# A change to a kernel

A Trainium2 kernel in Tile. Each change is traced through the code before it is run; then its result is given, and at the end why.

## The inputs

From the reference program:

~~~python
D_MODEL = 1024
BATCH = 1
SEQ = 1024
DEPTH = 2
GRID_W = 64
CTX_LEN = 256
N_EVEN = (DEPTH + 1) // 2
N_ODD = DEPTH // 2
EPS = 1e-6
ROPE_HEAD_DIM = 64
ROPE_FREQS = ROPE_HEAD_DIM // 4
ROPE_BASE = 10000.0
SC_WIDTH = D_MODEL // 2
DA_HEADS = 4
DA_HEAD_DIM = ROPE_HEAD_DIM
DA_V_DIM = 2 * DA_HEAD_DIM
DA_QK_WIDTH = DA_HEADS * 2 * DA_HEAD_DIM
DA_WIDTH = DA_HEADS * DA_V_DIM
Q_BLOCK = 128
EVEN_SPLITS = (SC_WIDTH, 2 * SC_WIDTH, 3 * SC_WIDTH, 3 * SC_WIDTH + DA_QK_WIDTH, 3 * SC_WIDTH + 2 * DA_QK_WIDTH)
EVEN_IN = 3 * SC_WIDTH + 2 * DA_QK_WIDTH + DA_WIDTH
EVEN_OUT = SC_WIDTH + DA_WIDTH
POOL_WINDOWS = (2, 4, 8, 16)
POOL_RADII = tuple(w // 2 for w in POOL_WINDOWS)
POOL_GROUPS = 4
POOL_WIDTH = D_MODEL // 2
POOL_GROUP_DIM = POOL_WIDTH // POOL_GROUPS
RET_HEADS = 4
RET_QK_DIM = ROPE_HEAD_DIM
RET_V_DIM = 2 * RET_QK_DIM
RET_QK_WIDTH = RET_HEADS * RET_QK_DIM
RET_WIDTH = RET_HEADS * RET_V_DIM
RET_CHUNK = 128
ODD_OUT = POOL_WIDTH + RET_WIDTH
~~~

The reference program's inputs, by name, type and shape:

~~~text
x: float32 [1, 1024, 1024]
c: float32 [1, 1024]
ctx: float32 [1, 256, 1024]
c_ctx: float32 [1024]
mod_w: float32 [2, 1024, 6144]
mod_b: float32 [2, 6144]
norm1_g: float32 [2, 1024]
norm2_g: float32 [2, 1024]
ev_w_in: float32 [1, 1024, 3072]
ev_w_out: float32 [1, 1024, 1024]
sc_conv_w: float32 [1, 3, 512]
da_q_norm: float32 [1, 64]
da_k_norm: float32 [1, 64]
da_lq1: float32 [1, 64]
da_lk1: float32 [1, 64]
da_lq2: float32 [1, 64]
da_lk2: float32 [1, 64]
da_subln_g: float32 [1, 128]
od_w_in: float32 [1, 1024, 2048]
od_w_out: float32 [1, 1024, 1024]
pool_w: float32 [1, 4, 128, 128]
pool_scale: float32 [1, 512]
ret_decay_f: float32 [1, 4]
ret_decay_b: float32 [1, 4]
ret_gn_g: float32 [1, 128]
ffn_w_up: float32 [2, 1024, 5632]
ffn_conv_w: float32 [2, 3, 2816]
ffn_conv_b: float32 [2, 2816]
ffn_w_down: float32 [2, 2816, 1024]
~~~

## The kernel

This version passes the check below. Parts that the changes do not touch are left out, as marked.

~~~python
from contextlib import ExitStack, nullcontext
from functools import partial
import numpy as np
import concourse.bass as bass
import concourse.tile as tile
from concourse import mybir
F32 = mybir.dt.float32
F32R = mybir.dt.float32r
AF = mybir.ActivationFunctionType
ALU = mybir.AluOpType
AX = mybir.AxisListType
PSUM = bass.MemoryType.PSUM
DRAM = bass.MemoryType.DRAM
P = 128
D = 1024
SEQ = 1024
CTX = 256
TOT = SEQ + CTX
GRID_W = 64
FF = 2816
NF = FF // P
EPS = 1e-6
LAM0 = 0.2
RC = 256
_VECS = [("n1g0", 8), ("n2g0", 8), ("n1g1", 8), ("n2g1", 8), ("modb0", 48), ("modb1", 48), ("scw", 12),
         ("fcw0", 66), ("fcw1", 66), ("fcb0", 22), ("fcb1", 22), ("subg", 1), ("gng", 1), ("psc", 4),
         ("dcol", 4), ("drep", 8)]
VOFF = {}
_o = 0
for _n, _c in _VECS:
    VOFF[_n] = (_o, _c)
    _o += _c
NV = _o
PLAIN = 2
PRE = 3
FEAT = (("g", 0), ("p", 3), ("g", 1), ("p", 2), ("g", 2), ("p", 1), ("p", 0), ("g", 3))
RFILL = [2, 3, 4, 5, 5, 6, 7, 7, 8, 9, 9, 10, 11, 12, 13, 14, 15, 15, 16]
GAHEAD = 3
XLOAD = (1, 2, 3, 4, 6, 8, 10, 12)
NORM0 = (67, 70)
DOWN = ((1, 0, 0), (5, 1, 4), (6, 1, 0), (3, 1, 0), (7, 1, 4), (2, 0, 0), (4, 0, 4))
MODT = 4
MOD0 = "VTVVTVVTVTVVTVVT"
class Pool:
    def __init__(self, pool, tags):
        self.pool, self.tags = pool, tags
    def tile(self, shape, dt, tag=None, name=None, bufs=None):
        tag, bufs = self.tags.get(tag, (tag, bufs))
        return self.pool.tile(shape, dt, tag=tag, name=name, bufs=bufs)
def drain(gen):
    for _ in gen:
        pass
def pace(gen, i, n, total):
    for _ in range((i + 1) * total // n - i * total // n):
        next(gen, None)
def weave(*gens):
    live = [[g, n, 0] for g, n in gens]
    while live:
        e = min(live, key=lambda e: (e[2] + 0.5) / e[1])
        if next(e[0], StopIteration) is StopIteration:
            live.remove(e)
        e[2] += 1
class WStream:
    def __init__(self, nc, pool, units, ahead):
        self.nc, self.pool, self.units, self.ahead = nc, pool, units, ahead
        self.out, self.emitted, self.i = [], 0, 0
    def load(self, u, raw=None):
        if raw is None:
            raw = self.pool.tile([P, 1024], F32, tag="wr", name="wr", bufs=2)
        o = raw if len(u.shape) == 2 else raw.rearrange("p (a b) -> p a b", a=u.shape[1])
        self.last = self.nc.sync.dma_start(o, u)
        return raw
    def split(self, raw, eng):
        n = raw.shape[1]
        hi = self.pool.tile([P, 1024], F32R, tag="wh", name="wh", bufs=5)[:, :n]
        self.nc.scalar.copy(hi, raw)
        lo = self.pool.tile([P, 1024], F32R, tag="wl", name="wl", bufs=5)[:, :n]
        eng.tensor_tensor(lo, raw, hi.bitcast(F32), op=ALU.subtract)
        return hi, lo
    def _emit(self):
        nc, u = self.nc, self.units[self.emitted]
        if callable(u):
            self.out.append(u())
        else:
            self.out.append(self.split(self.load(u), nc.vector))
        self.emitted += 1
    def prefetch(self):
        while self.emitted < min(len(self.units), self.i + 1 + self.ahead):
            self._emit()
    def get(self):
        self.prefetch()
        r = self.out[self.i]
        self.out[self.i] = None
        self.i += 1
        return r
class Net:
    def __init__(self, nc, tc, ctx, I, O):
        self.nc, self.tc, self.ctx, self.I, self.O = nc, tc, ctx, I, O
        self.const = ctx.enter_context(tc.tile_pool(name="const", bufs=1))
        self.ring = ctx.enter_context(tc.tile_pool(name="ring", bufs=2))
        self.tmp = Pool(ctx.enter_context(tc.tile_pool(name="tmp", bufs=1)), {"t2k": ("t2k", 4)})
        self.dram = ctx.enter_context(tc.tile_pool(name="dram", bufs=1, space=DRAM))
        c = self.const
        self.ccol = c.tile([P, 8, 2], F32, name="ccol")
        nc.sync.dma_start(self.ccol, I["ccol"])
        self.vec = c.tile([P, NV], F32, name="vec")
        nc.scalar.dma_start(self.vec, I["vec"])
        self.ident = c.tile([P, P], F32, name="ident")
        nc.scalar.dma_start(self.ident, I["ident"])
        self.ones = c.tile([P, 1], F32, name="ones")
        nc.vector.memset(self.ones, 1.0)
        self.mhalf = c.tile([P, 8], F32, name="mhalf")
        nc.vector.memset(self.mhalf, -0.5)
        dt = lambda n, s: self.dram.tile(s, F32, name=n)
# ... lines 115 to 123 left out
        self.v2D = dt("v2D", [TOT, 512])
        self.sgD = dt("sgD", [512, SEQ])
        self.pvD = dt("pvD", [512, SEQ])
        self.mix2 = dt("mix2", [D, SEQ])
# ... lines 128 to 141 left out
    def ffn_plan(G):
        plan, due = [], None
        for f0 in range(0, NF, G):
            n = min(G, NF - f0)
            for f in range(f0, f0 + n):
                plan.append(("u", f, 1))
                if due is not None:
                    plan.append(due)
                    due = None
            due = ("d", f0, n)
        return plan + [due]
    def _ffn_units(self, units, L, G):
        up, dn = self.I[f"w_up{L}"], self.I[f"w_dn{L}"]
        for kind, f, n in self.ffn_plan(G):
            units.extend([up[f, 0], up[f, 1]] if kind == "u" else [dn[f + j] for j in range(n)])
    def _lat_units(self, units, L):
        up, dn = self.I[f"w_up{L}"], self.I[f"w_dn{L}"]
        units.extend([up[f, i] for f in range(PLAIN) for i in range(2)])
        first = range(PLAIN, PLAIN + PRE)
        units.extend([partial(self.up_unit, up, f, 0) for f in first])
        units.extend([partial(self.up_unit, up, f, i, i == 1) for f in first for i in range(1, 4)])
        units.extend([partial(self.up_unit, up, f, i) for f in range(PLAIN + PRE, NF) for i in range(4)])
        units.extend([partial(self.down_unit, dn, p, f) for p, _, _ in DOWN for f in range(0, NF // 2, 2)])
    def v(self, name, i=0, n=1):
        o = VOFF[name][0] + i
        return self.vec[:, o:o + n]
    def mm3(self, out, L, R, first, last, chained=False):
        mm = partial(self.nc.tensor.matmul, skip_group_check=True) if chained else self.nc.tensor.matmul
        mm(out, L[0], R[0], start=first, stop=False)
        mm(out, L[0], R[1], start=False, stop=False)
        self.last_mm = mm(out, L[1], R[0], start=False, stop=last)
    def gemm(self, out, W, hs, T, rot=0):
        hs = hs[rot:] + hs[:rot]
        wh = W[0].rearrange("p (k m) -> p k m", k=8)
        wl = W[1].rearrange("p (k m) -> p k m", k=8)
        for k in range(8):
            self.mm3(out, (wh[:, k, :], wl[:, k, :]), (hs[k][:, 0, :T], hs[k][:, 1, :T]), k == 0, k == 7)
    def gemm_tok(self, out, W, hs, o):
        for k in range(8):
            wh, wl = (a.rearrange("p (k n) -> p k n", k=2)[:, k % 2, :] for a in W[k // 2])
            self.mm3(out, (hs[k][:, 0, o:o + P], hs[k][:, 1, o:o + P]), (wh, wl), k == 0, k == 7)
    def mod_start(self, hp, psA, first):
        nc, tc, I = self.nc, self.tc, self.I
        c = self.const
        self.silc = c.tile([P, 8, 2], F32, name="silc")
        nc.scalar.activation(self.silc, self.ccol, AF.Silu)
        self.modA = c.tile([P, 16, 2], F32, name="modA")
        self.modB = c.tile([P, 32, 2], F32, name="modB")
        self.modC = c.tile([P, 48, 4], F32, name="modC")
        self.modD = c.tile([P, 16, 4], F32, name="modD")
        gs = c.tile([P, 8, 2], F32, name="gsA")
        self.gs = {(0, 1, v): gs[:, :, v] for v in range(2)}
        self.last_mm = None
        crow = self.crow = self.bgp.tile([P, 2, 1024], F32, name="crow")
        for v in range(2):
            for h in range(2):
                rb = psA.tile([P, 512], F32, tag="tp", name="crb")
# ... lines 199 to 203 left out
        with tc.tile_pool(name="ms", bufs=1) as ms:
            nt = 0
            for i in range(16):
                k, mt = i // 2, i // 2 + i % 2 * 8
                w = hp.tile([P, 1024], F32, tag="h", name="msw")
                e = MOD0[i]
                if e == "T":
                    nc.sync.dma_start(w, I["mod0k"][nt])
                    nt += 1
                    ps = psA.tile([P, 512], F32, tag="tp", name="msps")[:, :2]
# ... lines 214 to 229 left out
    def matvec(self, w, nv, dst, pool):
        for v in range(nv):
            j = pool.tile([P, 1024], F32, tag="mbj", name="mbj", bufs=1)
            self.nc.vector.scalar_tensor_tensor(j, in0=w, scalar=1.0, in1=self.crow[:, v, :], op0=ALU.mult,
                                                op1=ALU.mult, accum_out=dst(v))
    def gscale(self, gname, sc):
        t = self.const.tile([P, 8], F32, name=f"gs{len(self.gs)}")
        self.nc.vector.scalar_tensor_tensor(t, in0=sc, scalar=1.0, in1=self.v(gname, 0, 8), op0=ALU.add, op1=ALU.mult)
        return t
    def mod_rest0(self):
        nc, I, bgp = self.nc, self.I, self.bgw
        for mt in range(32):
            w = bgp.tile([P, 1024], F32, tag="mbw", name="mbw", bufs=2)
            with self.tc.issue_after(self.ws.last.ins):
                nc.sync.dma_start(w, I["mod0T"][16 + mt])
            self.matvec(w, 2, lambda v: self.modB[:, mt, v:v + 1], bgp)
            yield
        mb = self.v("modb0", 16, 32)
        nc.vector.tensor_tensor(self.modB, self.modB, mb.unsqueeze(2).broadcast_to([P, 32, 2]), op=ALU.add)
        for v in range(2):
            self.gs[(0, 2, v)] = self.gscale("n2g0", self.modB[:, 16:24, v])
# ... lines 251 to 280 left out
    def mod_piece(self, w, c, d):
        self.nc.vector.scalar_tensor_tensor(w, in0=w, scalar=1.0, in1=c, op0=ALU.mult, op1=ALU.mult, accum_out=d)
    def rstd(self, st, n, scale, bias, tmp):
        nc = self.nc
        vv = tmp.tile([P, 8], F32, tag="sm", name="vv", bufs=8)[:, :n]
        nc.vector.tensor_scalar(vv, st, scale, bias, op0=ALU.mult, op1=ALU.add)
        r = tmp.tile([P, 8], F32, tag="sm", name="rr", bufs=8)[:, :n]
        self.last_pow = nc.gpsimd.tensor_tensor(r, vv, self.mhalf[:, :n], op=ALU.pow)
        return r
    def in_order(self):
        return self.tc.issue_after(self.last_mm.ins) if self.last_mm else nullcontext()
    def colsum(self, st, sq, n):
        with self.in_order():
            for j in range(n):
                self.nc.tensor.matmul(st[:, j:j + 1], sq[:, j * P:(j + 1) * P], self.ones, start=True, stop=True)
    def bcast(self, rb, r, n):
        with self.in_order():
            for j in range(n):
                self.nc.tensor.transpose(rb[:, j * P:(j + 1) * P], r[:, j:j + 1].broadcast_to([P, P]), self.ident)
    def norm(self, xk, T, gs, sh, alloc, tmp, ps, hs, fast=False, keep=None, late=False, on_pe=False):
# ... lines 301 to 303 left out
        if on_pe:
            st = ps.tile([P, 512], F32, tag="st", name="st", bufs=1)
        for k in range(8):
            s = tmp.tile([P, 512], F32, tag="t2k", name="sq")[:, :T]
            nc.scalar.activation(s, xk(k), AF.Square)
            if on_pe:
                for j in range(n):
                    nc.tensor.matmul(st[:, j:j + 1], s[:, j * P:(j + 1) * P], self.ones, start=k == j == 0, stop=k == 7,
                                     skip_group_check=True)
                continue
# ... lines 314 to 318 left out
        if not on_pe:
# ... lines 320 to 322 left out
            st = ps.tile([P, 512], F32, tag="st", name="st", bufs=1)
            self.colsum(st, acc[0], n)
        r = self.rstd(st[:, :n], n, 1.0 / D, EPS, tmp)
        yield
        gs = gs() if callable(gs) else gs
        rb = ps.tile([P, 512], F32, tag="tp", name="rb")
        self.bcast(rb, r, n)
        for k in range(8):
            t = keep(k) if keep else tmp.tile([P, 512], F32, tag="t2k", name="nt")[:, :T]
# ... lines 332 to 343 left out
    def rope(self, src, A, B, tmp):
        nc = self.nc
        m1 = tmp.tile([P, 512], F32, tag="qr", name="m1")
# ... lines 347 to 349 left out
        m2 = tmp.tile([P, 512], F32, tag="t2k", name="m2")
# ... lines 351 to 356 left out
    def rope_tabs(self, qp):
        nc, I = self.nc, self.I
        cosF = qp.tile([P, 8, 64], F32, name="cosF")
        sinS = qp.tile([P, 8, 64], F32, name="sinS")
        nc.scalar.dma_start(cosF, I["cosF"])
        nc.scalar.dma_start(sinS, I["sinS"])
        return cosF, sinS
    def ev_in(self):
        nc, tc, I = self.nc, self.tc, self.I
        with ExitStack() as s0:
            hp = s0.enter_context(tc.tile_pool(name="hp", bufs=16, reuse_waits="tile"))
            self.bgp = s0.enter_context(tc.tile_pool(name="bgp", bufs=1, reuse_waits="tile"))
            ps = s0.enter_context(tc.tile_pool(name="psA", bufs=2, space=PSUM, reuse_waits="tile"))
            alloc = lambda: hp.tile([P, 2, 512], F32R, tag="h", name="h")
            allocc = lambda: hp.tile([P, 2, CTX], F32R, tag="hc", name="hc", bufs=8)
            hs = {c: [] for c in range(3)}
            chunks = ((2, 256, 1), (0, 512, 0), (1, 512, 0))
            with tc.tile_pool(name="xp", bufs=4, reuse_waits="tile") as xp:
                tl, nm = {}, {}
                def load(c, T):
                    src = I["ctxT"] if c == 2 else I["xT"][c]
                    tl[c] = []
                    for q in range(4):
                        t = xp.tile([P, 2, 512], F32, tag="xr", name="xr", bufs=8)
                        nc.sync.dma_start(t[:, :, :T], src[:, q * 2:(q + 1) * 2, :])
                        tl[c].append(t)
# ... lines 383 to 399 left out
            self.bgw = s0.enter_context(tc.tile_pool(name="bgw", bufs=1, reuse_waits="tile"))
            with tc.tile_pool(name="qkp", bufs=1, reuse_waits="tile") as qp:
                self.ev_qkv(qp, ps, hs)
            with tc.tile_pool(name="gp", bufs=1, reuse_waits="tile") as gp:
                weave((self.ev_gates(gp, ps, hs), 36), (self.mod_rest0(), 32), (self.att_ctx(gp, ps), 30))
    def ev_qkv(self, qp, ps, hs):
        nc, I = self.nc, self.I
        cosF, sinS = self.rope_tabs(qp)
        qkg = qp.tile([P, 4, 64], F32, name="qkg")
# ... lines 409 to 411 left out
        for n, i in (("q", 0), ("k", 2)):
            A = qp.tile([P, 8, 64], F32, name=f"A{n}")
            B = qp.tile([P, 8, 64], F32, name=f"B{n}")
# ... lines 415 to 419 left out
        for proj in ("v", "k", "q"):
            W = [self.ws.get() for _ in range(4)]
            for tt in (8, 9, 0, 1, 2, 3, 4, 5, 6, 7):
                c, o = (2, (tt - 8) * P) if tt >= 8 else (tt // 4, (tt % 4) * P)
                pt = ps.tile([P, 512], F32, tag="mm", name="pt", bufs=5)
                self.gemm_tok(pt, W, hs[c], o)
                if len(late) > 1 or (late and proj == "v"):
                    late.pop(0)()
                if proj == "v":
                    vt = tmp.tile([P, 512], F32, tag="t2k", name="vt")
# ... lines 430 to 437 left out
    def qk_post(self, pt, AB, gain, tt, tmp):
        nc = self.nc
        g3 = lambda a: a.rearrange("p (g d) -> p g d", g=8)
        sq = tmp.tile([P, 512], F32, tag="t2k", name="qsq")
        nc.scalar.activation(sq, pt, AF.Square)
        ss = tmp.tile([P, 8], F32, tag="sm", name="ss", bufs=8)
        nc.vector.tensor_reduce(ss, g3(sq), axis=AX.X, op=ALU.add)
        r = self.rstd(ss, 8, 1.0 / 64, EPS, tmp)
        qn = tmp.tile([P, 512], F32, tag="t2k", name="qn")
        nc.vector.tensor_tensor(g3(qn), g3(pt), r.unsqueeze(2).broadcast_to([P, 8, 64]), op=ALU.mult)
        if tt < 8:
            return self.rope(qn, AB[0][:, tt, :], AB[1][:, tt, :], tmp)
        qr = tmp.tile([P, 512], F32, tag="qr", name="qr")
        nc.vector.tensor_tensor(g3(qr), g3(qn), gain.unsqueeze(1).broadcast_to([P, 8, 64]), op=ALU.mult)
        return qr
    def to_rows(self, qr, dst, tt, tmp, ps, scale=None):
        nc = self.nc
        tp = ps.tile([P, 512], F32, tag="tp", name="tpq")
        for j in range(4):
            nc.tensor.transpose(tp[:, j * P:(j + 1) * P], qr[:, j * P:(j + 1) * P], self.ident)
        to = tmp.tile([P, 512], F32, tag="t2k", name="to")
        if scale is None:
            nc.scalar.copy(to, tp)
        else:
            nc.scalar.mul(to, tp, scale)
        nc.sync.dma_start(dst[:, :, tt * P:(tt + 1) * P], to.rearrange("p (h t) -> p h t", h=4))
    CH = ((2, 256, SEQ), (0, 512, 0), (1, 512, 512))
    def ev_gates(self, gp, ps, hs):
        nc = self.nc
        for i in range(4):
            cs = gp.tile([P, TOT], F32, tag="cs", name="cs", bufs=1)
            W = self.ws.get()
            for c, T, o in self.CH:
                pt = ps.tile([P, 512], F32, tag="mm", name="pc", bufs=5)
# ... lines 472 to 474 left out
            u = gp.tile([P, TOT + 4], F32, tag="u", name="u", bufs=1)
            for z in (0, SEQ + 1, SEQ + 2, TOT + 3):
                nc.gpsimd.memset(u[:, z:z + 1], 0.0)
            W = self.ws.get()
            for c, T, o in self.CH:
                pt = ps.tile([P, 512], F32, tag="mm", name="px", bufs=5)
# ... lines 481 to 484 left out
            cv = gp.tile([P, TOT], F32, tag="cv", name="cv", bufs=1)
# ... lines 486 to 491 left out
            W = self.ws.get()
            for c, T, o in self.CH:
                pt = ps.tile([P, 512], F32, tag="mm", name="pb", bufs=5)
# ... lines 495 to 500 left out
    def att_ctx(self, gp, ps):
        self.att_small(gp)
        yield
        pp = Pool(ps, {"S": ("st", 1), "w": ("tp", 2)})
        ap = Pool(gp, {t: (t, 1) for t in ("kraw", "k0", "k1", "vh", "vl", "qraw", "qa0", "qa1", "qb0", "qb1", "s1", "osq",
                                          "osb", "p0", "p1", "pth", "ptl", "e1", "r1")})
# ... lines 507 to 519 left out
    def att_small(self, pool):
        nc, c = self.nc, self.const
        lq = pool.tile([P, 4, 64], F32, name="lq", tag="lq", bufs=1)
        nc.scalar.dma_start(lq, self.I["lqk"])
        le = c.tile([P, 2], F32, name="le")
# ... lines 525 to 528 left out
        self.nlam = c.tile([P, 1], F32, name="nlam")
        nc.vector.tensor_tensor(self.nlam, le[:, 1:2], le[:, 0:1], op=ALU.subtract)
        nc.vector.tensor_scalar(self.nlam, self.nlam, LAM0, None, op0=ALU.subtract)
        self.subg = c.tile([P, 1], F32, name="subg8")
# ... lines 533 to 562 left out
    def att_head(self, ap, h, t0, N):
        nc = self.nc
        K = []
        n = N // P
        for m in range(2):
            raw = ap.tile([P, N], F32, tag="kraw", name="kraw")
            for d in range(2):
                nc.sync.dma_start(raw[d * 64:(d + 1) * 64, :], self.kT[m * 64:(m + 1) * 64, h, t0:t0 + N])
            kt = ap.tile([P, N], F32R, tag=f"k{m}", name=f"k{m}")
# ... lines 572 to 574 left out
        raw = ap.tile([P, N], F32, tag="kraw", name="vraw")
        nc.sync.dma_start(raw.rearrange("p (t v) -> p t v", t=n),
                          self.vD[t0:t0 + N, h * P:(h + 1) * P].rearrange("(t p) v -> p t v", p=P))
        vh = ap.tile([P, N], F32R, tag="vh", name="vh")
        nc.scalar.copy(vh, raw)
        vl = ap.tile([P, N], F32R, tag="vl", name="vl")
        nc.vector.tensor_tensor(vl, raw, vh.bitcast(F32), op=ALU.subtract)
        return K, vh, vl
    def out_proj(self, xk, T, o, v, src, alloc, tmp, ps, gate):
        nc = self.nc
        tiles = []
        for k in range(8):
            raw = tmp.tile([P, 512], F32, tag="t2k", name="mraw")[:, :T]
# ... lines 588 to 593 left out
        for m in range(8):
            W = self.ws.get()
            pt = ps.tile([P, 512], F32, tag="mm", name="po")
# ... lines 597 to 599 left out
    def conv_silu(self, L, f, a, t, N, silu=True):
        nc = self.nc
        w = [self.v(f"fcw{L}", i * NF + f) for i in range(3)]
        nc.scalar.activation(t, a[:, 1:N + 1], AF.Identity, bias=self.v(f"fcb{L}", f), scale=w[1])
        nc.vector.scalar_tensor_tensor(t, in0=a[:, 0:N], scalar=w[0], in1=t, op0=ALU.mult, op1=ALU.add)
        nc.vector.scalar_tensor_tensor(t, in0=a[:, 2:N + 2], scalar=w[2], in1=t, op0=ALU.mult, op1=ALU.add)
        if silu:
            nc.scalar.activation(t, t, AF.Silu)
    def ffn(self, L, xk, N, hs, G, alloc, big, ps, gate):
        nc = self.nc
        g = {}
        def up(f):
            W = self.ws.get()
            a = big.tile([P, N + 2], F32, tag="a", name="a")
            nc.gpsimd.memset(a[:, 0:1], 0.0)
            nc.gpsimd.memset(a[:, N + 1:N + 2], 0.0)
            pt = ps.tile([P, 512], F32, tag="mm", name="pab")
            self.gemm(pt[:, :N], W, hs, N, 4)
            W = self.ws.get()
            self.gemm(pt[:, N:2 * N], W, hs, N)
            nc.scalar.copy(a[:, 1:N + 1], pt[:, :N])
            b = big.tile([P, N], F32, tag="b", name="b")
            nc.scalar.mul(b, pt[:, N:2 * N], 0.5)
            t = big.tile([P, N], F32, tag="cv", name="fcv")
            self.conv_silu(L, f, a, t, N, False)
            e = big.tile([P, N], F32, tag="e", name="e")
# ... lines 626 to 631 left out
        def down(f0, n):
            W = [self.ws.get() for _ in range(n)]
            for m0 in range(0, 8, 2):
                pt = ps.tile([P, 512], F32, tag="mm", name="pd")
# ... lines 636 to 651 left out
    def up_unit(self, up, f, i, again=False):
# ... lines 653 to 658 left out
        if i == 1:
            r1 = self.r1 = self.rw.tile([P, 2048], F32, tag="r1", name="r1")
# ... lines 661 to 664 left out
        if i == 2:
            s34 = self.rw.tile([P, 1024], F32, tag="s34", name="s34")
# ... lines 667 to 669 left out
    def prod(self, out, W, half, B, new=True):
        for k in range(4):
            ks = slice((half * 4 + k) * P, (half * 4 + k + 1) * P)
            self.mm3(out, (W[0][:, ks], W[1][:, ks]), (B[k][:, 0, :], B[k][:, 1, :]), new and k == 0, k == 3, True)
    def up_plain(self, L, hs, nm, big, ps):
        nc = self.nc
        W, pt, a = {}, {}, {}
        for n, (f, c, i) in enumerate((f, c, i) for c in range(2) for f in range(2) for i in range(2)):
            if c == 0:
                W[f, i] = self.ws.get()
            pt[f, c, i] = ps.tile([P, 512], F32, tag="mm", name="pu")
            self.gemm(pt[f, c, i], W[f, i], hs[c], 512, 4 - 4 * i)
            if n == 0:
                drain(nm)
            if i and (c or f == 0):
                if f not in a:
                    a[f] = self.a_tile(big)
# ... lines 687 to 689 left out
            if i and c:
                t = big.tile([P, SEQ], F32, tag="cv", name="fcv", bufs=2)
# ... lines 692 to 696 left out
    def a_tile(self, big):
        a = big.tile([P, SEQ + 2], F32, tag="a", name="a", bufs=1)
        self.nc.gpsimd.memset(a[:, 0:1], 0.0)
        self.nc.gpsimd.memset(a[:, SEQ + 1:SEQ + 2], 0.0)
        return a
    def up_sums(self, hs, alloc):
        nc = self.nc
        T = {i: [None] * 4 for i in (1, 2, 3, 4)}
        def split(i, k, w):
            t = T[i][k] = alloc[i]()
            nc.scalar.copy(t[:, 0, :], w)
            V.tensor_tensor(t[:, 1, :], w, t.bitcast(F32)[:, 0, :], op=ALU.subtract)
        V = nc.vector
        w12, w22 = [hs[2](k) for k in range(4)], [hs[2](k + 4) for k in range(4)]
        b11, b21 = ([t.bitcast(F32) for t in hs[0][i:i + 4]] for i in (0, 4))
        for k in range(4):
            w3 = self.tmp.tile([P, 512], F32, tag="t2k", name="w3")
# ... lines 714 to 720 left out
        for k in range(4):
            w4 = self.tmp.tile([P, 512], F32, tag="t2k", name="w4")
# ... lines 723 to 726 left out
    def up_pre(self, hs, ps):
        W = self.ws.get()
        pt = []
        for half, B in ((0, hs[0][:4]), (1, hs[0][4:])):
            pt.append(ps.tile([P, 512], F32, tag="mm", name="P0"))
            self.prod(pt[-1], W, half, B)
        return pt
    def up_pair(self, L, f, hs, T, big, ps, pre=None):
        nc = self.nc
        B11, B21, B22 = hs[0][:4], hs[0][4:], hs[1][4:]
        t2k = lambda n: self.tmp.tile([P, 512], F32, tag="t2k", name=n)
        u = lambda n: big.tile([P, 512], F32, tag="u", name=n, bufs=3)
        a = self.a_tile(big)
        t = big.tile([P, SEQ], F32, tag="cv", name="fcv", bufs=2)
        p1, u2, p5 = t2k("p1"), t2k("u2"), u("p5")
        V = nc.vector.tensor_tensor
        if pre:
            A, C = pre
            nc.scalar.copy(p1, A)
            yield
        else:
            W0 = self.ws.get()
            A, C = (ps.tile([P, 512], F32, tag="mm", name=n) for n in ("PA", "PC"))
# ... lines 750 to 759 left out
        B = ps.tile([P, 512], F32, tag="mm", name="PB")
# ... lines 761 to 778 left out
    def down_unit(self, dn, p, f):
        nc, ws = self.nc, self.ws
        H = NF // 2
        n = min(2, H - f)
        src = lambda i, j: dn[j * H + f:j * H + f + n, :, i * 512:(i + 1) * 512].rearrange("f p m -> p f m")
        V = nc.vector.tensor_tensor
        new = lambda: self.ring.tile([P, 1024], F32, tag="wr", name="wr", bufs=2)[:, :n * 512]
# ... lines 786 to 788 left out
        if p == 5:
            S = self.dS[f] = self.dalloc()[:, :n * 512]
# ... lines 791 to 793 left out
        S = self.dS[f]
# ... lines 795 to 799 left out
    def down(self, xk, galloc, ps, gate, done):
        nc = self.nc
        H = NF // 2
        steps = [(p, f) for p, _, _ in DOWN for f in range(H)]
        T, gs = {}, {}
        def load(p, f):
            raw = self.tmp.tile([P, 512], F32, tag="t2k", name="gr")
# ... lines 807 to 830 left out
        for p, c, m0 in DOWN:
            chain = {1: "A", 6: "A", 7: "A", 4: "A", 5: "B", 3: "B", 2: "C"}[p]
            new = chain not in pt
            if new:
                pt[chain] = [ps.tile([P, 512], F32, tag="mm", name="pd") for _ in range(4)]
            for f in range(H):
                while loads and len(steps) - len(loads) <= i + GAHEAD:
                    load(*loads.pop(0))
                if f % 2 == 0:
                    W = self.ws.get()
# ... lines 841 to 852 left out
    def ret_small(self):
        nc, c = self.nc, self.const
        lgc = c.tile([P, 4], F32, name="lgc")
        nc.scalar.activation(lgc, self.v("dcol", 0, 4), AF.Exp)
        nc.vector.tensor_scalar(lgc, lgc, -1.0, None, op0=ALU.mult)
        lgr = c.tile([P, 4, 2], F32, name="lgr")
        nc.scalar.activation(lgr, self.v("drep", 0, 8).rearrange("p (h f) -> p h f", h=4), AF.Exp)
        nc.vector.tensor_scalar(lgr, lgr, -1.0, None, op0=ALU.mult)
        cdec = c.tile([P, 4], F32, name="cdec")
        nc.scalar.activation(cdec, lgc, AF.Exp, scale=float(RC))
        kpos = c.tile([P, 2, 2], F32, name="kpos")
        nc.scalar.dma_start(kpos, self.I["kpos"])
        kdc = c.tile([P, 2, 4, 2], F32, name="kdc")
# ... lines 866 to 868 left out
        self.qsc = c.tile([P, 1], F32, name="qsc")
# ... lines 870 to 872 left out
    def od_tok(self, qp, ps, hs):
# ... lines 874 to 876 left out
        def kdecay(kv, tt):
            kd = tmp.tile([P, 512], F32, tag="t2k", name="kd").rearrange("p (h f d) -> p h f d", h=4, f=2)
            c = self.kdc[:, tt % 2]
            nc.vector.tensor_tensor(kd, kv.unsqueeze(2).broadcast_to([P, 4, 2, 64]),
                                    c.unsqueeze(3).broadcast_to([P, 4, 2, 64]), op=ALU.mult)
            nc.sync.dma_start(self.kdD[tt * P:(tt + 1) * P], kd.rearrange("p h f d -> p h (f d)"))
        late = []
        for proj in ("qk", "v"):
            W = [self.ws.get() for _ in range(4)]
            for tt in (4, 5, 6, 7, 0, 1, 2, 3, 8, 9):
                c, o = (2, (tt - 8) * P) if tt >= 8 else (tt // 4, (tt % 4) * P)
                pt = ps.tile([P, 512], F32, tag="mm", name="pt")
                self.gemm_tok(pt, W, hs[c], o)
                if len(late) > 1 or (late and proj == "v"):
                    late.pop(0)()
                if proj == "v":
                    vt = tmp.tile([P, 512], F32, tag="t2k", name="vt")
# ... lines 894 to 902 left out
    def od_feat(self, fp, ps, hs):
        nc = self.nc
        for kind, b in FEAT:
            W = self.ws.get()
            for c in range(2):
                pt = ps.tile([P, 512], F32, tag="mm", name="pf")
                self.gemm(pt, W, hs[c], 512)
                t = self.tmp.tile([P, 512], F32, tag="t2k", name="ft")
                nc.scalar.activation(t, pt, AF.Copy if kind == "p" else AF.Silu)
                dst = self.pvD if kind == "p" else self.sgD
                nc.sync.dma_start(dst[b * P:(b + 1) * P, c * 512:(c + 1) * 512], t)
                yield
    def pool_group(self, g, rp, ps, pw, ecnt):
        nc = self.nc
        R = (1, 2, 4, 8)[g]
        N = SEQ
        L = N + 2 * R
        a = rp.tile([P, SEQ + 16], F32, tag="pa", name="pa", bufs=1)
# ... lines 921 to 924 left out
        while w < 2 * R:
            n = L - 2 * w + 1
            nx = rp.tile([P, SEQ + 16], F32, tag="pt", name="ptree", bufs=2)
            nc.vector.tensor_tensor(nx[:, :n], cur[:, 0:n], cur[:, w:w + n], op=ALU.add)
            cur, w = nx, 2 * w
        sm = rp.tile([P, SEQ + 16], F32, tag="pt", name="psum", bufs=2)
# ... lines 931 to 937 left out
        for c in range(2):
            pt = ps.tile([P, 512], F32, tag="rst", name="pp")
            nc.tensor.matmul(pt, pw[:, g, :], y[:, c * 512:(c + 1) * 512], start=True, stop=True)
            o = rp.tile([P, 512], F32, tag="ry", name="po")
# ... lines 942 to 944 left out
    def ret_tabs(self, rp):
        nc, I = self.nc, self.I
        t = {}
        for n, s in (("absd", [P, 2, RC]), ("msk", [P, 2, 2, RC]), ("qpos", [P, RC]), ("pool_w", [P, 4, P]),
                     ("ecnt", [P, 4, 2, 8])):
            t[n] = rp.tile(s, F32, name=n, tag=n, bufs=1)
            nc.scalar.dma_start(t[n], I[n])
        return t
    def ret_states(self, h, rp, ps, t, out):
        nc = self.nc
        M = rp.tile([P, 2, RC], F32, tag="M", name="M")
        M2 = rp.tile([P, 2, RC], F32, tag="am", name="M2")
# ... lines 957 to 960 left out
        QD = rp.tile([P, RC], F32, tag="QD", name="QD")
        nc.scalar.activation(QD, t["qpos"], AF.Exp, scale=self.lgc[:, h:h + 1])
        V = rp.tile([P, 10, P], F32, tag="V", name="V")
        nc.sync.dma_start(V, self.v2D[:, h * P:(h + 1) * P].rearrange("(t p) v -> p t v", p=P))
        kd = rp.tile([P, 10, P], F32, tag="kd", name="kdt")
        nc.sync.dma_start(kd, self.kdD[:, h, :].rearrange("(t p) v -> p t v", p=P))
        q = rp.tile([P, SEQ], F32, tag="q", name="q")
        for d in range(2):
            nc.sync.dma_start(q[d * 64:(d + 1) * 64, :], self.qkT[0:64, h, :])
        kT = rp.tile([64, SEQ], F32, tag="kT", name="kTt")
        nc.sync.dma_start(kT, self.qkT[64:128, h, :])
        yield
        St = rp.tile([P, 4, P], F32, tag="St", name="St")
        kvs = {}
        for c in (4, 0, 1, 2, 3):
            if c in (4, 2):
                kp = ps.tile([P, 4, P], F32, tag="at", name="kv")
# ... lines 978 to 982 left out
        F, B = slice(0, 64), slice(64, 128)
# ... lines 984 to 993 left out
    def ret_scores(self, c, rp, ps, e):
        nc, q, kT = self.nc, e["q"], e["kT"]
        cs = slice(c * RC, (c + 1) * RC)
        at = ps.tile([P, 2, RC], F32, tag="at", name="at")
        for t in range(2):
            j0 = c * RC + t * P
            nc.tensor.matmul(at[:, t, :], kT[:, j0:j0 + P], q[0:64, cs], start=True, stop=True)
        am = rp.tile([P, 2, RC], F32, tag="am", name="am")
        nc.vector.tensor_tensor(am, at, e["M"], op=ALU.mult)
        qd = rp.tile([P, RC], F32, tag="qd", name="qd")
        nc.vector.tensor_tensor(qd, q[:, cs], e["QD"], op=ALU.mult)
        e["am"], e["qd"] = am, qd
    def ret_out(self, c, rp, ps, e, am, qd):
        nc, V = self.nc, e["V"]
        if c % 2 == 0:
            e["o"] = ps.tile([P, 512], F32, tag="o", name="o")
        o = e["o"]
        oc = o[:, (c % 2) * RC:(c % 2 + 1) * RC]
        for t in range(2):
            nc.tensor.matmul(oc, V[:, c * 2 + t, :], am[:, t, :], start=t == 0, stop=False)
        nc.tensor.matmul(oc, e["St"][:, c, :], qd, start=False, stop=True)
        if c % 2 == 1:
            sq = e["sq"] = self.tmp.tile([P, 512], F32, tag="t2k", name="rsq")
            nc.scalar.activation(sq, o, AF.Square)
            y = e["y"] = rp.tile([P, 512], F32, tag="ry", name="ry")
            nc.scalar.mul(y, o, self.v("gng"))
    def ret_stats(self, h, c0, rp, ps, sq, y):
        nc = self.nc
        st = ps.tile([P, 512], F32, tag="rst", name="rst")
        self.colsum(st, sq, 4)
        r = self.rstd(st[:, :4], 4, 1.0 / P, EPS, rp)
        sg = rp.tile([P, 512], F32, tag="sg", name="sg")
        nc.sync.dma_start(sg, self.sgD[h * P:(h + 1) * P, c0:c0 + 512])
        return r, sg
    def ret_norm(self, h, c0, rp, ps, r, sg, y):
        nc = self.nc
        nc.vector.tensor_tensor(y, y, sg, op=ALU.mult)
        rb = ps.tile([P, 512], F32, tag="rst", name="rrb")
        self.bcast(rb, r, 4)
        nc.vector.tensor_tensor(y, y, rb, op=ALU.mult)
        nc.sync.dma_start(self.mix2[512 + h * P:512 + (h + 1) * P, c0:c0 + 512], y)
    def retention(self, rp, ps, feat, t):
        done = [0]
        e = [{} for _ in range(4)]
        late = []
        pools = []
        def fill(n):
            while done[0] < n:
                next(feat, None)
                done[0] += 1
                kind, b = FEAT[(done[0] - 1) // 2]
                if kind == "p" and done[0] % 2 == 0:
                    pools.append(self.pool_group(b, rp, ps, t["pool_w"], t["ecnt"]))
                    next(pools[-1])
                    late.append((item + 3, lambda: next(pools.pop(0))))
        def at(n, f, *a):
            late.append((n, lambda: f(*a)))
        item = 0
        gen = self.ret_states(0, rp, ps, t, e[0])
        for n in RFILL[:2]:
            next(gen)
            fill(n)
        prev = None
        for item in range(17):
            h, c = item // 4, item % 4
            if h < 4:
                self.ret_scores(c, rp, ps, e[h])
                if c in (0, 2) and h < 3:
                    if c == 0:
                        gen = self.ret_states(h + 1, rp, ps, t, e[h + 1])
                    next(gen)
            for w in [w for w in late if w[0] <= item]:
                late.remove(w)
                w[1]()
            if prev:
                h1, c1, am, qd = prev
                self.ret_out(c1, rp, ps, e[h1], am, qd)
                if c1 % 2:
                    a = (h1, (c1 - 1) * RC, rp, ps)
                    def stats(a=a, sq=e[h1]["sq"], y=e[h1]["y"], item=item):
                        r = self.ret_stats(*a, sq, y)
                        at(item + 2, lambda: self.ret_norm(*a, *r, y))
                    at(item + 1, stats)
            prev = h < 4 and (h, c, e[h]["am"], e[h]["qd"])
            fill(RFILL[2 + item])
        for _ in range(3):
            item += 1
            for w in [w for w in late if w[0] <= item]:
                late.remove(w)
                w[1]()
    def attention(self):
        nc, tc, I = self.nc, self.tc, self.I
        B = self.modB
        with ExitStack() as s:
            cp = s.enter_context(tc.tile_pool(name="cp", bufs=1, reuse_waits="tile"))
            ap = s.enter_context(tc.tile_pool(name="ap", bufs=1, reuse_waits="tile"))
            pp = s.enter_context(tc.tile_pool(name="psS", bufs=1, space=PSUM, reuse_waits="tile"))
            xc = cp.tile([P, 8, CTX], F32, name="xc")
            xk = lambda k: xc[:, k, :]
            s4c = lambda: cp.tile([P, 2, CTX], F32R, tag="s4c", name="s4c", bufs=14)
            tmp = self.tmp
            ps = Pool(pp, {"mm": ("mm", 3), "tp": ("mm", 3), "st": ("mm", 3)})
            def chain():
                op = self.out_proj(xk, CTX, SEQ, 1, self.mix, s4c, tmp, ps, lambda m, v: B[:, m, v:v + 1])
                next(op)
                nc.sync.dma_start(xc, I["ctxT"])
                yield
                yield from op
                hs = []
                yield from self.norm(xk, CTX, self.gs[(0, 2, 1)], lambda k: B[:, 8 + k, 1:2], s4c, tmp, ps, hs, True)
                big = Pool(cp, {"a": ("a", 2), "b": ("b", 1), "cv": ("cv", 2), "e": ("e", 1)})
                yield from self.ffn(0, xk, CTX, hs, 4, s4c, big, ps, lambda m: B[:, 24 + m, 1:2])
                nc.sync.dma_start(self.xcD, xc)
            at = Pool(ap, {t: (t, 2) for t in ("k0", "k1", "vh", "vl", "qa0", "qa1", "qb0", "qb1", "s1", "p0", "p1",
                                               "e1", "r1")})
            pw = Pool(pp, {"w": ("w", 2), "S": ("S", 1)})
            ch = chain()
            for _ in range(11):
                next(ch)
            weave((ch, 9 + 2 + 22 + 6 * 4 - 11), (self.att_lat(at, pw), 68))
    def rest(self, stop=99):
        nc, tc, I, O = self.nc, self.tc, self.I, self.O
# ... lines 1116 to 1118 left out
        p4 = p4s.enter_context(tc.tile_pool(name="s4", bufs=16, reuse_waits="tile"))
        s4 = lambda: p4.tile([P, 2, 512], F32R, tag="s4", name="s4")
        def x_tiles(c):
            es = ExitStack()
            xp = es.enter_context(tc.tile_pool(name=f"x{c}", bufs=1, side="right", reuse_waits="tile"))
            x = xp.tile([P, 8, 512], F32, name=f"x{c}")
            def load(src):
                for m in range(0, 8, 2):
                    nc.sync.dma_start(x[:, m:m + 2, :], src[c, :, m:m + 2, :])
                    yield
            return es, (lambda k: x[:, k, :]), load
        def tail(L, xin, xmid, src, gate1, gs, sh, gate2, done, step=lambda phase, i, alloc: None):
            with ExitStack() as s:
                p2 = s.enter_context(tc.tile_pool(name="s5", bufs=1, reuse_waits="tile"))
                s5 = lambda: p2.tile([P, 2, 512], F32R, tag="s5", name="s5", bufs=8)
                s6 = lambda: p2.tile([P, 2, 512], F32R, tag="s6", name="s6", bufs=4)
                pF = s.enter_context(tc.tile_pool(name="psF", bufs=1, space=PSUM, reuse_waits="tile"))
                ps = Pool(pF, {t: ("mm", 8) for t in ("mm", "tp", "st")})
                hs = [[], []]
                e1, x1, load1 = x_tiles(1)
# ... lines 1139 to 1146 left out
                def spill(c, x):
                    for m in range(0, 8, 2):
                        o = xmid[c, :, m:m + 2, :]
                        nc.sync.dma_start(o, x(slice(m, m + 2)))
# ... lines 1151 to 1155 left out
                with tc.tile_pool(name="fl", bufs=1, reuse_waits="tile") as fl:
# ... lines 1157 to 1162 left out
                    T = self.up_sums(hs + [x1], {1: s4, 2: s5, 3: s5, 4: s6})
                    e1.close()
                    with tc.tile_pool(name="rw", bufs=1, reuse_waits="tile") as rw:
# ... lines 1166 to 1168 left out
                        alloc = (lambda: rw.tile([P, 512], F32, tag="cr1", name="cr1"),
                                 lambda: rw.tile([P, 256], F32, tag="mw1", name="mw1", bufs=3))
# ... lines 1171 to 1176 left out
                self.dalloc = lambda: p4.tile([P, 1024], F32, tag="s4", name="s4f")
                self.dS = {}
                turn = [0]
                def galloc():
                    turn[0] += 1
                    return s6() if turn[0] % 3 == 0 else s5()
# ... lines 1183 to 1189 left out
        def done0(c, m, xk, ps):
            nc.sync.dma_start(self.xD[1][c, :, m, :], xk[c](m))
            if m == 7:
                pn.pool, pn.tags = ps.pool, ps.tags
                nm.append(self.norm(xk[c], 512, lambda: self.gs[(1, 1, 0)], lambda k: C[:, k, 0:1], s4, tmp, pn, hs[c], True,
                                    late=True))
                next(nm[-1])
        mods = []
        def step0(phase, i, alloc):
            if phase == 0:
                if i == 0:
                    mods.append(self.mod_layer1(*alloc, True))
                pace(mods[0], i, 7 * (NF - PLAIN), 129)
            if phase == 1 and i in NORM0:
                next(nm[0])
# ... lines 1205 to 1208 left out
        with ExitStack() as s:
            pG = s.enter_context(tc.tile_pool(name="psG", bufs=1, space=PSUM, reuse_waits="tile"))
            ps = Pool(pG, {"mm": ("mm", 2), "at": ("at", 2), "o": ("o", 2), "rst": ("rst", 2), "tp": ("rst", 2), "st": ("rst", 2)})
            with ExitStack() as s2:
                qp = s2.enter_context(tc.tile_pool(name="qk1", bufs=1, reuse_waits="tile"))
                s4c = lambda: qp.tile([P, 2, CTX], F32R, tag="s4c", name="s4c", bufs=8)
                xc = qp.tile([P, 8, CTX], F32, name="xc1")
# ... lines 1216 to 1228 left out
                mp = s.enter_context(tc.tile_pool(name="mp", bufs=1, side="right", reuse_waits="tile"))
                md = s2.enter_context(tc.tile_pool(name="md", bufs=1, side="right", reuse_waits="tile"))
                mods.append(self.mod_layer1(lambda: md.tile([P, 512], F32, tag="cr2", name="cr2"),
                                            lambda: md.tile([P, 512], F32, tag="mw2", name="mw2", bufs=4), False))
# ... lines 1233 to 1239 left out
            with ExitStack() as s2:
                rp = s2.enter_context(tc.tile_pool(name="rp", bufs=1, reuse_waits="tile"))
                rr = Pool(rp, {t: (t, 2) for t in ("am", "qd", "ry", "rsq", "sg", "M", "QD", "V", "q", "St", "kT")} | {"kd": ("kd", 1)})
                self.retention(rr, ps, self.od_feat(rp, ps, hs), tabs)
        if stop < 3:
# ... lines 1245 to 1251 left out
class AttBlock:
    def __init__(self, net, ap, pp, h, q0, Q, head, k0, nk):
# ... lines 1254 to 1258 left out
        for m in range(2):
            raw = ap.tile([P, Q], F32, tag="qraw", name="qraw")
            for d in range(2):
                nc.sync.dma_start(raw[d * 64:(d + 1) * 64, :], net.qT[m * 64:(m + 1) * 64, h, q0:q0 + Q])
            a = ap.tile([P, Q], F32R, tag=f"qa{m}", name=f"qa{m}")
            nc.scalar.copy(a, raw)
            b = ap.tile([P, Q], F32R, tag=f"qb{m}", name=f"qb{m}")
            nc.vector.tensor_tensor(b, raw, a.bitcast(F32), op=ALU.subtract)
            self.q.append((a, b))
        self.s1 = ap.tile([P, 4], F32, tag="s1", name="s1")
        self.sq = net.tmp.tile([P, 512], F32, tag="t2k", name="osq")[:, :Q]
        self.o = net.tmp.tile([P, 512], F32, tag="t2k", name="osb")[:, :Q]
        self.st = {}
    def scores(self, qt):
        nc, ap, nk = self.nc, self.ap, self.nk
        qs = slice(qt * P, (qt + 1) * P)
        s2 = ap.tile([P, 4], F32, tag="s2", name="s2", bufs=4)
        p = []
        for m in range(2):
            sv = self.pp.tile([P, nk], F32, tag="S", name="S")
# ... lines 1279 to 1283 left out
            e = ap.tile([P, nk], F32, tag=f"p{m}", name=f"p{m}")
            nc.scalar.activation(e, sv, AF.Exp, bias=s2[:, m:m + 1],
                                 accum_out=self.s1[:, qt:qt + 1] if m == 0 else s2[:, 2:3])
            p.append(e)
        self.st[qt] = (p, s2)
    def combine(self, qt):
        nc = self.nc
        p, s2 = self.st[qt]
        nc.vector.reciprocal(s2[:, 3:4], s2[:, 2:3])
        nc.vector.scalar_tensor_tensor(s2[:, 3:4], in0=s2[:, 3:4], scalar=self.net.nlam, in1=self.s1[:, qt:qt + 1],
                                       op0=ALU.mult, op1=ALU.mult)
        if COMB[qt] == 0:
            nc.vector.scalar_tensor_tensor(p[0], in0=p[1], scalar=s2[:, 3:4], in1=p[0], op0=ALU.mult, op1=ALU.add)
        else:
            nc.scalar.mul(p[1], p[1], s2[:, 3:4])
            nc.gpsimd.tensor_tensor(p[0], p[0], p[1], op=ALU.add)
    def product(self, qt):
        nc, ap, net = self.nc, self.ap, self.net
        nkt = self.nk // P
        p = self.st.pop(qt)[0][0]
        if qt % 2 == 0:
            self.pt = [ap.tile([P, nkt, 256], F32R, tag=t, name=t) for t in ("pth", "ptl")]
        pth, ptl = self.pt
        cs = slice((qt % 2) * P, (qt % 2 + 1) * P)
        for k0 in range(0, nkt, 4):
            n = min(4, nkt - k0)
            tp = self.pp.tile([P, 4, P], F32, tag="w", name="tpp")
# ... lines 1311 to 1315 left out
        if qt % 2 == 1:
            pv = self.pp.tile([P, 512], F32, tag="w", name="pv")[:, :256]
# ... lines 1318 to 1323 left out
    def stats(self):
        nc, ap, net, s1 = self.nc, self.ap, self.net, self.s1
        n = self.Q // P
        st = self.pp.tile([P, 512], F32, tag="w", name="ost")
        net.colsum(st, self.sq, n)
        e = ap.tile([P, 4], F32, tag="e1", name="e1")
        nc.vector.scalar_tensor_tensor(e[:, :n], in0=s1[:, :n], scalar=EPS, in1=s1[:, :n], op0=ALU.mult, op1=ALU.mult)
        nc.vector.scalar_tensor_tensor(e[:, :n], in0=st[:, :n], scalar=1.0 / P, in1=e[:, :n], op0=ALU.mult, op1=ALU.add)
        self.r = ap.tile([P, 4], F32, tag="r1", name="r1")
        nc.gpsimd.tensor_tensor(self.r[:, :n], e[:, :n], net.mhalf[:, :n], op=ALU.pow)
    def out(self):
        nc, net, o = self.nc, self.net, self.o
        rb = self.pp.tile([P, 512], F32, tag="w", name="orb")
        net.bcast(rb, self.r, self.Q // P)
        nc.vector.tensor_tensor(o, o, rb[:, :self.Q], op=ALU.mult)
        nc.sync.dma_start(net.mix[512 + self.h * P:512 + (self.h + 1) * P, self.q0:self.q0 + self.Q], o)
COMB = (0, 0, 0, 0)
def build(nc, tc, I, O, stop=99):
    with ExitStack() as ctx:
        n = Net(nc, tc, ctx, I, O)
        n.ev_in()
        n.attention()
        if stop >= 1:
            n.rest(stop)
        return n
def _cols(a):
    a = np.asarray(a).reshape(-1)
    return a.reshape(-1, P).T
def _units(w):
    M = w.shape[1]
    return w.reshape(8, P, M // P, P).transpose(2, 1, 0, 3).reshape(M // P, P, 1024)
def _tok(w):
    return w.reshape(4, 2, P, 512).transpose(0, 2, 1, 3).reshape(4, P, 1024)
def layout(**inp):
    a = {k: np.asarray(v) for k, v in inp.items()}
    f = np.float32
    A = {}
# ... lines 1361 to 1420 left out
def declare(nc, arrays):
    I = {k[3:]: nc.dram_tensor(k, list(v.shape), F32, kind="ExternalInput").ap() for k, v in arrays.items()}
    O = {"out": nc.dram_tensor("out", [2, P, 8, 512], F32, kind="ExternalOutput").ap()}
    return I, O
def kernel(**inputs):
    import concourse.bacc as bacc
    from concourse.bass_utils import run_bass_kernel_spmd
    arrays = layout(**inputs)
    nc = bacc.Bacc("TRN2", target_bir_lowering=False, num_devices=1)
    I, O = declare(nc, arrays)
    with tile.TileContext(nc) as tc:
        build(nc, tc, I, O)
    r = run_bass_kernel_spmd(nc, [arrays], core_ids=[0])
    o = np.asarray(r.results[0]["out"])
    return o.transpose(0, 3, 2, 1).reshape(1, SEQ, D)
~~~

## The check

Each version is built for the chip and then run in the instruction-level simulator with its race detector on. The run must end, and the outputs must be finite and agree with the reference within bounds. A version can fail by a data race, a semaphore race, a deadlock, NaN or inf, wrong values, a read of memory that it has not written, or a refusal by the build. The simulator fills memory that was never written with NaN and refuses most reads of bytes that still belong to an earlier tile. Tile gives a tile its slot at its first write; tiles of one tag take their slots in the order in which the code first writes them, while other ready work may be reordered; a deadlock over slots is found when the kernel is built.

## Change 1, to the kernel above

~~~diff
--- before.py
+++ after.py
@@ -34,7 +34,7 @@
 PLAIN = 2
 PRE = 3
 FEAT = (("g", 0), ("p", 3), ("g", 1), ("p", 2), ("g", 2), ("p", 1), ("p", 0), ("g", 3))
-RFILL = [2, 3, 4, 5, 5, 6, 7, 7, 8, 9, 9, 10, 11, 12, 13, 14, 15, 15, 16]
+RFILL = [2, 3, 4, 5, 5, 6, 7, 7, 8, 9, 9, 10, 11, 12, 13, 14, 15, 15, 15]
 GAHEAD = 3
 XLOAD = (1, 2, 3, 4, 6, 8, 10, 12)
 NORM0 = (67, 70)
@@ -1081,6 +1081,7 @@
             for w in [w for w in late if w[0] <= item]:
                 late.remove(w)
                 w[1]()
+            fill(16)
     def attention(self):
         nc, tc, I = self.nc, self.tc, self.I
         B = self.modB
~~~

### Trace

1. The diff, hunk by hunk.
   - `RFILL`: the last entry goes from 16 to 15, so the in-loop fill target at the last item changes. Each fill advances `od_feat`: one `ws.get()` per two units, PSUM tag `mm` (2 slots), `tmp` tag `t2k`, and one DMA into `pvD` or `sgD`.
   - `retention`, tail loop: `fill(16)` is added after the late-work scan of each of three trips. No shape, pool or semaphore is named.

2. Count of targets. `RFILL` has 19 entries. `for n in RFILL[:2]` takes 2 and 3, and `fill(RFILL[2 + item])` with item 0..16 takes indices 2..18.
   - Item 0 fills to 4, item 8 to 9, item 15 (index 17) to 15.
   - Item 16 (index 18) was 16 and is now 15, which does nothing because `done[0]` is already 15.
   - The first tail trip calls `fill(16)` and runs one unit. The second and third trips do nothing.
   - All 16 units still run, so no weight unit is left unconsumed.

3. Which unit moves? `od_feat` loops over `FEAT` with `c` in 0, 1 and yields after each DMA, so the 16th `next` is entry 7, `("g", 3)`, with c = 1.
   - Its write is `dst[b * P:(b + 1) * P, c * 512:(c + 1) * 512]` with dst = `sgD`: rows 384:512, columns 512:1024.
   - Unit 15 is the same entry with c = 0, and it already fetched `W`. The matmul therefore has its operands, and the later issue does not change the order of `ws.get()`.

4. Does the moved fill disturb `pools` or `late`? In `fill`, `kind` is "g" for entry 7, so the `kind == "p"` branch is not taken and nothing is appended after the last scan. The last pool entry is 6, `("p", 0)`, done at unit 14, item 14, and due at 17. It runs in the first tail trip as before. This closes.

5. Who reads rows 384:512 of `sgD`? `ret_stats` does: `nc.sync.dma_start(sg, self.sgD[h * P:(h + 1) * P, c0:c0 + 512])`. By hand:
   - First reader: item 1 has h = 0, c = 1. Item 2 runs `ret_out` for (0, 1) and appends `stats` at 3. It reads rows 0:128, columns 0:512, written by unit 1 before the item loop. Good.
   - Middle: (1, 3) is item 7. Item 8 runs its output and `stats` is due at 9, reading rows 128:256, columns 512:1024. These come from entry 2, c = 1, unit 6, filled at item 3 (`RFILL[5]` = 6). Good.
   - (3, 1) is item 13, output at 14, `stats` at 15, reading rows 384:512, columns 0:512. These come from unit 15, filled at item 14 (`RFILL[16]` = 15). Good.
   - Last: (3, 3) is item 15. Item 16 runs `ret_out` and calls `at(item + 1, stats)` with due 17, c0 = 2 * 256 = 512. It reads rows 384:512, columns 512:1024, which is exactly unit 16.

6. Order in the first tail trip: `item += 1` gives 17. The scan takes every entry with `w[0] <= 17`, `stats` included, and `w[1]()` emits the `sg` load. Only afterwards does `fill(16)` emit the store. Previously the store came at the end of item 16, before this scan.

7. Could dependency tracking put the store first? Edges follow the order in which the code emits the accesses. The load is emitted first and the store second on the same bytes, so the edge makes the store wait for the load. That is not an unordered pair, so no data race arises. The store waits on the load and the load does not wait on the store, so no cycle arises either.

8. Is there an earlier writer of these bytes? `sgD` is its own DRAM tile, `dt("sgD", [512, SEQ])`. The only printed writer is `od_feat`, whose other units cover other rows or columns, and the tail loop is the last chance before use. The bytes were never written, so the simulator supplies NaN.

9. Consumption: the closure `ret_norm` is due at default item 16 + 2 = 18. It computes `y = y * sg`, then stores to `mix2` rows 896:1024, columns 512:1024. These are mixed activations feeding the output projection. The consuming lines in `rest` are left out.

10. Weighing: the inverted load and store of the last `sgD` block is certain on every schedule. The cause is a read of unwritten DRAM. The simulator is described as filling such memory with NaN, so the expected report is NaN on the way. A report naming the unwritten read is the near alternative. Counts, weight order and pool work closed cleanly.

Verdict before the run: it produces NaN or inf (chance of passing: 2 in 100).

### Result

The version produced NaN or inf.

~~~text
NonfiniteError: sgD_88 has 65536 nan elements, 100%
~~~

## Why change 1 failed

Another version passed the same check. Against the failing version:

~~~diff
--- before.py
+++ after.py
@@ -1021,10 +1021,11 @@
         nc = self.nc
         st = ps.tile([P, 512], F32, tag="rst", name="rst")
         self.colsum(st, sq, 4)
-        r = self.rstd(st[:, :4], 4, 1.0 / P, EPS, rp)
+        return self.rstd(st[:, :4], 4, 1.0 / P, EPS, rp)
+    def ret_gate(self, h, c0, rp):
         sg = rp.tile([P, 512], F32, tag="sg", name="sg")
-        nc.sync.dma_start(sg, self.sgD[h * P:(h + 1) * P, c0:c0 + 512])
-        return r, sg
+        self.nc.sync.dma_start(sg, self.sgD[h * P:(h + 1) * P, c0:c0 + 512])
+        return sg
     def ret_norm(self, h, c0, rp, ps, r, sg, y):
         nc = self.nc
         nc.vector.tensor_tensor(y, y, sg, op=ALU.mult)
@@ -1072,7 +1073,8 @@
                     a = (h1, (c1 - 1) * RC, rp, ps)
                     def stats(a=a, sq=e[h1]["sq"], y=e[h1]["y"], item=item):
                         r = self.ret_stats(*a, sq, y)
-                        at(item + 2, lambda: self.ret_norm(*a, *r, y))
+                        sg = self.ret_gate(*a[:3]) if item < 16 else None
+                        at(item + 2, lambda: self.ret_norm(*a, r, sg or self.ret_gate(*a[:3]), y))
                     at(item + 1, stats)
             prev = h < 4 and (h, c, e[h]["am"], e[h]["qd"])
             fill(RFILL[2 + item])
~~~

The rule comes from the code: the producer of a DRAM block must be emitted before its reader, because Tile's dependency tracking orders accesses as emitted. With the last `RFILL` entry at 15, the fill of item 16 emits nothing. After `ret_out` for h = 3, c = 3, item 16 appends `stats` for 17, so the first tail trip runs `nc.sync.dma_start(sg, self.sgD[...])` on rows 384:512, columns 512:1024, and only then `fill(16)` emits the `("g", 3)`, c = 1 store that writes them. That block is 128 × 512 = 65536 elements, all unwritten, exactly the message's count and 100%.

In the passing kernel, the final 16 put that store at the end of item 16, before the load at 17.

The repair splits the load out as `ret_gate`. The last `stats` has item = 16, so `if item < 16` gives None and the load is emitted inside the lambda at 18, the second tail trip, after `fill(16)` in the first. The earlier gates still load at `stats`. This is a cure: the true bytes are read.

By the code, a chip (not run) would be harmed too: it would multiply `y` by whatever `sgD` held, and the store would wait for that load.

The trace in hindsight. The forecast was right. Steps 5 and 6 decided it: the last reader is due at 17 and its scan precedes `fill(16)`. Step 4 is false: "done at unit 14, item 14, and due at 17. It runs in the first tail trip". `RFILL[15]` = 14 is used at item 13, so the entry is due at 16 and runs in the scan of item 16; its finding that nothing is stranded stands. The result settles step 10's doubt between NaN and a refused read: the NaN was reported, on `sgD` itself. Step 9 rested on left-out lines of `rest` for the consumer; the verdict did not need them.

To carry over. When a paced producer such as `fill` is moved relative to a queue of deferred work, list for its last unit which deferred load reads that block and check that the store is emitted before it.
